# A change to a kernel

A Trainium2 kernel in raw Bass. Each change is traced through the code before it is run; then its result is given, and at the end why.

## The inputs

From the reference program:

~~~python
D_MODEL = 1024
BATCH = 1
SEQ = 128
DEPTH = 1
DEC_BATCH = 1
DEC_SEQ = 1024
PAST_LEN = 128
GRID_W = 64
CONV_WIDTH = D_MODEL // 2
MLSTM_HEADS = 4
MLSTM_DH = (D_MODEL // 2) // MLSTM_HEADS
MLSTM_W = MLSTM_HEADS * MLSTM_DH
MLSTM_CHUNK = 64
N_DIRS = 2
IN_COLS = 3 * CONV_WIDTH + 4 * MLSTM_W + 2 * N_DIRS * MLSTM_HEADS
PEER_HEADS = 8
PEER_DQ = 256
PEER_NKEYS = 128
PEER_N = PEER_NKEYS * PEER_NKEYS
PEER_TOPK = 16
PEER_BLOCK = 128
EPS = 1e-6
kernel_name = 'hymba_shortconv_bimlstm_peer_dit_step'
_drawn_inputs = setup_inputs
def setup_inputs(seed: int = 0) -> dict:
    key = jax.random.key(seed)
    ks = jax.random.split(key, 24)
    nrm = jax.random.normal
    D = D_MODEL
    f = jnp.float32
    return {
        'x_prompt': nrm(ks[0], (BATCH, SEQ, D), f),
        'x_sample': nrm(ks[1], (DEC_BATCH, DEC_SEQ, D), f),
        'state_C': 0.5 * nrm(ks[2], (DEC_BATCH, DEPTH, N_DIRS, MLSTM_HEADS, MLSTM_DH, MLSTM_DH), f),
        'state_n': 0.5 * nrm(ks[3], (DEC_BATCH, DEPTH, N_DIRS, MLSTM_HEADS, MLSTM_DH), f),
        'state_m': nrm(ks[4], (DEC_BATCH, DEPTH, N_DIRS, MLSTM_HEADS), f),
        'c': nrm(ks[5], (DEC_BATCH, D), f),
        'c_ctx': nrm(ks[6], (D,), f),
        'w_ada': 0.5 * D ** -0.5 * nrm(ks[7], (DEPTH, D, 6 * D), f),
        'b_ada': 0.01 * nrm(ks[8], (DEPTH, 6 * D), f),
        'g_norm1': 1.0 + 0.01 * nrm(ks[9], (DEPTH, D), f),
        'w_in': D ** -0.5 * nrm(ks[10], (DEPTH, D, IN_COLS), f),
        'b_igate': 0.1 * nrm(ks[11], (DEPTH, N_DIRS, MLSTM_HEADS), f),
        'b_fgate': 3.0 + 0.1 * nrm(ks[12], (DEPTH, N_DIRS, MLSTM_HEADS), f),
        'conv_w': 3.0 ** -0.5 * nrm(ks[13], (DEPTH, 3, CONV_WIDTH), f),
        'conv_b': 0.01 * nrm(ks[14], (DEPTH, CONV_WIDTH), f),
        'g_mlstm': 1.0 + 0.01 * nrm(ks[15], (DEPTH, MLSTM_HEADS, MLSTM_DH), f),
        'w_out': D ** -0.5 * nrm(ks[16], (DEPTH, D, D), f),
        'g_norm2': 1.0 + 0.01 * nrm(ks[17], (DEPTH, D), f),
        'peer_wq': D ** -0.5 * nrm(ks[18], (DEPTH, D, PEER_HEADS * PEER_DQ), f),
        'peer_k1': (PEER_DQ // 2) ** -0.5 * nrm(ks[19], (DEPTH, PEER_NKEYS, PEER_DQ // 2), f),
        'peer_k2': (PEER_DQ // 2) ** -0.5 * nrm(ks[20], (DEPTH, PEER_NKEYS, PEER_DQ // 2), f),
        'peer_u': D ** -0.5 * nrm(ks[21], (DEPTH, PEER_N, D), f),
        'peer_v': 0.3 * nrm(ks[22], (DEPTH, PEER_N, D), f),
        'g_final': 1.0 + 0.01 * nrm(ks[23], (D,), f),
    }
def setup_inputs(seed=0):
    import zlib
    import numpy as np
    out = dict(_drawn_inputs(seed))
    spreads = {}
    factors = {'state_C': 33.956,
     'state_n': 51.495,
     'state_m': 22.08,
     'g_norm1': 2.841,
     'conv_b': 44.738,
     'g_mlstm': 64.0,
     'g_norm2': 60.64,
     'g_final': 32.042}
    for name, (base, spread) in spreads.items():
        noise = np.random.default_rng([zlib.crc32(name.encode()), seed]).standard_normal(out[name].shape)
        drawn = base * np.exp(spread * noise) if base else spread * noise
        out[name] = __import__('jax').numpy.asarray(drawn.astype(out[name].dtype))
    for name, factor in factors.items():
        out[name] = (out[name] * factor).astype(out[name].dtype)
    return out
~~~

## The kernel

This version passes the check below. Parts that the changes do not touch are left out, as marked.

~~~python
from contextlib import ExitStack
import concourse.bass as bass
from concourse import mybir
ALU = mybir.AluOpType
ACT = mybir.ActivationFunctionType
F32 = mybir.dt.float32
U32 = mybir.dt.uint32
X = mybir.AxisListType.X
P = 128
D = 1024
KC = D // P
NT = 9
TOK = NT * P
BANK = 512
HEADS = 4
DH = 128
GRID = 64
PH = 8
TOPK = 16
KEYS = 128
EPS = 1e-6
LOW = -1.0e30
DROPPED = -3.0e38
KINDS = 7
CG, XG, BG, Q, K, V, OG = range(KINDS)
SPANS = [(0, 512), (512, 1024), (1024, TOK)]
def carry_wait(nc, t, engine):
    spot = t["carry"]
    if engine == "act":
        nc.scalar.copy(spot[:, 0:1], t["ident"][:, 0:1])
    elif engine == "pool":
        return nc.gpsimd.tensor_tensor(spot[:, 1:2], t["ident"][:, 0:1], t["ident"][:, 0:1], ALU.add)
    else:
        nc.vector.memset(spot[:, 2:3], 0.0)
def modulation_stage(nc, ctx, t, ident, hT, started):
    PIECES, SLOTS = 12, 4
    FIRST = 2 * D // BANK
    HS = 2
    with ExitStack() as own:
        def sb(name, shape):
            return own.enter_context(nc.sbuf_tensor(name, shape, F32))
        def sem(name):
            return ctx.enter_context(nc.semaphore(name))
        wada = sb("wada", [P, SLOTS, KC, BANK])
        cond, silu = sb("cond", [P, KC, 2]), sb("silu", [P, KC, 2])
        mod = sb("mod", [2, 6 * D])
        xt, ht = sb("xt", [P, SLOTS, D]), sb("ht", [P, HS, D])
        st = sb("st", [P, SLOTS, 4])
        gain, shift, g1 = sb("gain", [P, 2, D]), sb("shift", [P, 2, D]), sb("g1", [P, D])
        pick = sb("pick", [2, 2, P])
        ps_mod = [own.enter_context(nc.psum_tensor(f"ps_mod{j}", [P, BANK], F32)) for j in range(SLOTS)]
        ps = [own.enter_context(nc.psum_tensor(f"psn{j}", [P, 2 * BANK], F32)) for j in range(HS)]
        cond_in, bias_in, g1_in, spread = sem("cond_in"), sem("bias_in"), sem("g1_in"), sem("spread")
        piece_in = [sem(f"piece_in{j}") for j in range(SLOTS)]
        x_in = [sem(f"x_in{j}") for j in range(SLOTS)]
        piece_used, biased, silu_done = sem("piece_used"), sem("biased"), sem("silu_done")
        gain_read, shift_read, mod_out = sem("gain_read"), sem("shift_read"), sem("mod_out")
        meansq, rooted, normed = sem("meansq"), sem("rooted"), sem("normed")
        turned, evicted = sem("turned"), sem("evicted")
        with nc.Block() as block:
            @block.sync
            def _(sp):
                sp.dma_start(cond[:], t["cond"]).then_inc(cond_in, 16)
                sp.dma_start(mod[:], t["b_ada"].partition_broadcast(2)).then_inc(bias_in, 16)
                for j in range(FIRST):
                    sp.dma_start(wada[:, j], t["w_ada"][j]).then_inc(piece_in[j], 16)
                    if j == 1:
                        sp.dma_start(g1[:], t["g_norm1"].partition_broadcast(P)).then_inc(g1_in, 16)
                def load_x(i, j):
                    sp.wait_ge(normed, i * SLOTS + (j + 1))
                    sp.dma_start(xt[:, j], t["x"][i * SLOTS + j]).then_inc(x_in[j], 16)
                with sp.Fori(0, PIECES // SLOTS - 1) as i:
                    for j in range(SLOTS):
                        sp.wait_ge(piece_used, i * SLOTS + (j + 1))
                        sp.dma_start(wada[:, j], t["w_ada"][i * SLOTS + (j + FIRST)]).then_inc(piece_in[j], 16)
                        load_x(i, j)
                load_x(2, 0)
                sp.wait_ge(biased, PIECES)
                sp.dma_start(t["mod"], mod[:]).then_inc(mod_out, 16)
                sp.wait_ge(mod_out, 16)
            @block.gpsimd
            def _(pool):
                nc.gpsimd.memset(t["junk"][:, 0:1], 0.0).then_inc(normed, SLOTS)
                nc.gpsimd.memset(t["junk"][:, 1:2], 0.0).then_inc(turned, HS)
                nc.gpsimd.memset(t["junk"][:, 2:3], 0.0).then_inc(evicted, HS)
                nc.gpsimd.memset(ident[:], 1.0)
                nc.gpsimd.memset(pick[:], 1.0)
                pool.drain()
                nc.gpsimd.affine_select(out=pick[:], in_=pick[:], compare_op=ALU.is_equal, fill=0.0,
                                        base=0, pattern=[[-1, 2], [0, P]], channel_multiplier=1)
                pool.drain()
                nc.gpsimd.affine_select(out=ident[:], in_=ident[:], compare_op=ALU.is_equal, fill=0.0,
                                        base=0, pattern=[[-1, P]], channel_multiplier=1).then_inc(started, 1)
            @block.scalar
            def _(act):
                act.wait_ge(cond_in, 16)
                nc.scalar.activation(silu[:], cond[:], ACT.Silu).then_inc(silu_done, 1)
                for c in range(2):
                    act.wait_ge(spread, 2 * c + 2)
                    nc.scalar.copy(shift[:, c], ps[1][:]).then_inc(shift_read, 1)
                act.wait_ge(started, 1)
                def root_and_evict(i, j):
                    tile = i * SLOTS + j
                    act.wait_ge(meansq, tile + 1)
                    nc.scalar.activation(st[:, j, 2:3], st[:, j, 1:2], ACT.Sqrt).then_inc(rooted, 1)
                    act.drain()
                    act.wait_ge(turned, tile + (1 + HS))
                    carry_wait(nc, t, "act")
                    nc.scalar.copy(hT[:, :, bass.ts(tile, P)],
                                   ps[j % HS][:].rearrange("p (k n) -> p k n", k=KC)).then_inc(evicted, 1)
                with act.Fori(0, NT // SLOTS) as i:
                    for j in range(SLOTS):
                        root_and_evict(i, j)
                root_and_evict(2, 0)
            @block.tensor
            def _(pe):
                def multiply(i, j):
                    pe.wait_ge(piece_in[j], i * 16 + 16)
                    if not isinstance(i, int):
                        pe.wait_ge(biased, (i - 1) * SLOTS + (j + 1))
                    for k in range(KC):
                        last = nc.tensor.matmul(ps_mod[j][0:2, :], silu[:, k, :], wada[:, j, k, :], start=(k == 0),
                                                stop=(k == KC - 1))
                    last.then_inc(piece_used, 1)
                def turn(i, j):
                    pe.wait_ge(normed, i * SLOTS + (j + 1 + SLOTS))
                    pe.wait_ge(evicted, i * SLOTS + (j + 1))
                    for k in range(KC):
                        last = nc.tensor.transpose(ps[j % HS][:, k * P:(k + 1) * P],
                                                   ht[:, j % HS, k * P:(k + 1) * P], ident[:])
                    last.then_inc(turned, 1)
                pe.wait_ge(silu_done, 1)
                for j in range(FIRST):
                    multiply(0, j)
                pe.wait_ge(started, 1)
                pe.wait_ge(biased, FIRST)
                for c in range(2):
                    for slot, v in ((0, 1), (1, 0)):
                        if c:
                            pe.wait_ge((gain_read, shift_read)[slot], 1)
                        for a in range(2):
                            at = v * D + a * BANK
                            last = nc.tensor.matmul(ps[slot][:, a * BANK:(a + 1) * BANK], pick[:, c, :],
                                                    mod[:, at:at + BANK], start=True, stop=True)
                        last.then_inc(spread, 1)
                pe.wait_ge(gain_read, 2)
                pe.wait_ge(shift_read, 2)
                with pe.Fori(0, NT // SLOTS) as i:
                    for step, j in ((multiply, 0), (multiply, 1), (turn, 0), (multiply, 2), (turn, 1), (turn, 2),
                                    (multiply, 3), (turn, 3)):
                        step(i + 1 if step is multiply else i, j)
                turn(2, 0)
            @block.vector
            def _(dve):
                def bias(i, j):
                    dve.wait_ge(piece_used, i * SLOTS + (j + 1))
                    at = mod[:, j * BANK:(j + 1) * BANK] if isinstance(i, int) else \
                        mod[:, bass.ts(i * SLOTS + j, BANK)]
                    nc.vector.tensor_tensor(at, ps_mod[j][0:2, :], at, ALU.add).then_inc(biased, 1)
                def norm(i, j):
                    tile = i * SLOTS + j
                    s = j % HS
                    c = (tile + 7) // 8
                    dve.wait_ge(x_in[j], i * 16 + 16)
                    dve.wait_ge(turned, tile + 1)
                    nc.vector.tensor_tensor_reduce(out=ht[:, s], in0=xt[:, j], in1=xt[:, j], scale=1.0,
                                                   scalar=0.0, op0=ALU.mult, op1=ALU.add,
                                                   accum_out=st[:, j, 0:1])
                    dve.drain()
                    nc.vector.tensor_scalar(st[:, j, 1:2], st[:, j, 0:1], 1.0 / D, EPS, ALU.mult,
                                            ALU.add).then_inc(meansq, 1)
                    dve.wait_ge(rooted, tile + 1)
                    nc.vector.reciprocal(st[:, j, 3:4], st[:, j, 2:3])
                    dve.drain()
                    nc.vector.scalar_tensor_tensor(out=ht[:, s], in0=xt[:, j], scalar=st[:, j, 3:4],
                                                   in1=gain[:, c], op0=ALU.mult, op1=ALU.mult)
                    dve.drain()
                    nc.vector.tensor_tensor(ht[:, s], ht[:, s], shift[:, c], ALU.add).then_inc(normed, 1)
                dve.wait_ge(bias_in, 16)
                for j in range(FIRST):
                    bias(0, j)
                dve.wait_ge(g1_in, 16)
                for c in range(2):
                    dve.wait_ge(spread, 2 * c + 1)
                    nc.vector.scalar_tensor_tensor(out=gain[:, c], in0=ps[0][:], scalar=1.0, in1=g1[:],
                                                   op0=ALU.add, op1=ALU.mult).then_inc(gain_read, 1)
                dve.wait_ge(shift_read, 2)
                dve.drain()
                with dve.Fori(0, NT // SLOTS) as i:
                    for j in range(SLOTS):
                        norm(i, j)
                        bias(i + 1, j)
                norm(2, 0)
def mod_vector(t, cond, v):
    return t["mod"][cond, v * D:(v + 1) * D].partition_broadcast(P)
PROLOGUE = HANDED_ON = ("q", "v", "k")
BODY = ["ktok", "og", "vtok", "s", "u0", "a0", "cg", "kv0", "xg", "num0", "u1", "a1", "k", "kv1", "bg",
        "num1", "q", "v", "hT"]
NJ = len(BODY)
PROJ = {"cg": CG, "xg": XG, "bg": BG, "q": Q, "k": K, "v": V, "og": OG}
def region_of(name):
    return BODY.index(name) % 2
def left_out(h, name, region=None):
    if not isinstance(h, int) or h < HEADS - 1:
        return 0
    return sum(BODY.index(x) < BODY.index(name) and region in (None, region_of(x)) for x in HANDED_ON)
def job_done(h, name):
    return h * NJ + (len(PROLOGUE) + BODY.index(name) + 1 - left_out(h, name))
def region_free(h, name):
    r, j = region_of(name), BODY.index(name)
    before = sum(region_of(x) == r for x in PROLOGUE) + sum(region_of(x) == r for x in BODY[:j])
    return r, h * sum(region_of(x) == r for x in BODY) + (1 + before - left_out(h, name, r))
def region_free_first(name):
    return region_of(name), 1 + sum(region_of(x) == region_of(name) for x in PROLOGUE[:PROLOGUE.index(name)])
def evicted(h, name):
    r, value = region_free(h, name)
    return r, value + 1
def mixer_stage(nc, ctx, t, ident, hT, wo, gfin, wo_in, started):
    W = DH + 1
    with ExitStack() as own:
        def sb(name, shape):
            return own.enter_context(nc.sbuf_tensor(name, shape, F32))
        def sem(name):
            return ctx.enter_context(nc.semaphore(name))
# ... lines 225 to 249 left out
        ends, newm = sb("ends", [HEADS, 3, NT]), sb("newm", [HEADS, 2])
        def lent(tensor):
            return tensor[0:HEADS].rearrange("h c n -> h (c n)")
        gi, gf = [u[0:HEADS, :], y[0:HEADS, :]], [lent(qa), lent(kw)]
# ... lines 254 to 256 left out
        ps_cols = own.enter_context(nc.psum_tensor("psgc", [P, BANK], F32))
        region = [own.enter_context(nc.psum_tensor(f"region{r}", [P, 3 * BANK], F32)) for r in range(2)]
# ... lines 259 to 263 left out
        h_ready, rooted = sem("h_ready"), sem("h_rooted")
        meansq, state_in = sem("h_meansq"), [sem("state_in0"), sem("state_in1")]
# ... lines 266 to 271 left out
        def wait_evicted(eng, h, name):
            r, value = evicted(h, name)
            eng.wait_ge(free[r], value)
        def reg(name):
            return region[region_of(name)]
        def toks(name):
            return reg(name)[:, 0:TOK]
        def tiles(name):
            return reg(name)[:, 0:TOK].rearrange("p (c n) -> p c n", c=NT)
        def wide(name):
            return reg(name)[:].rearrange("p (b n) -> p b n", b=3)[:, :, 0:3 * W].rearrange(
                "p b (c n) -> p b c n", c=3)
        def wide_at(name, c):
            return reg(name)[:, (c // 3) * BANK + (c % 3) * W:(c // 3) * BANK + (c % 3 + 1) * W]
        with nc.Block() as block:
            @block.sync
            def _(sp):
                for tensor, name in ((wg, "w_gate"), (gb, "b_gate"), (m0, "m0")):
                    sp.dma_start(tensor[:], t[name]).then_inc(g_in, 16)
                def load_w(h, name):
                    sp.dma_start(w[:, PROJ[name]], t["w_in"][h, PROJ[name]]).then_inc(w_in[PROJ[name]], 16)
                def store_new(h, d):
                    sp.wait_ge(new_ready, h * 2 + (d + 1))
                    sp.dma_start(t["new_C"][d, h], new[:, d, 0:DH]).then_inc(new_out[d], 16)
                    sp.dma_start(t["new_n"][d, h], new[:, d, DH:W]).then_inc(new_out[d], 16)
                def store_mixed(h, g, name):
                    wait_evicted(sp, h, name)
                    sp.dma_start(t["cat"][:, :, g * HEADS + h, :].rearrange("n p c -> p n c"),
                                 mixed[:, g].rearrange("p (n c) -> p n c", n=NT)).then_inc(mixed_out[g], 16)
                for name in (*PROLOGUE, "og"):
                    load_w(0, name)
                sp.dma_start(conv[:], t["conv"]).then_inc(small_in, 16)
                sp.dma_start(gm[:], t["g_mlstm"]).then_inc(small_in, 16)
                sp.dma_start(states[:, 1], t["state"][0, 0]).then_inc(state_in[0], 16)
                for name in ("cg", "xg", "bg"):
                    load_w(0, name)
                for j, name in enumerate(PROLOGUE):
                    sp.wait_ge(jobs_done, j + 1)
                    load_w(1, name)
                sp.wait_ge(g_args, 2)
                sp.dma_start(t["new_m"], newm[:]).then_inc(g_out, 16)
                for h in range(HEADS):
                    for name in BODY:
                        to = h + (2 if name in HANDED_ON else 1)
                        if name in PROJ and to < HEADS:
                            sp.wait_ge(jobs_done, job_done(h, name))
                            load_w(to, name)
                        if name in ("bg", "hT"):
                            store_mixed(h, int(name == "hT"), name)
                        if name in ("kv0", "kv1"):
                            store_new(h, int(name[-1]))
                        elif name == "num0":
                            sp.wait_ge(jobs_done, job_done(h, "num0"))
                            sp.dma_start(states[:, NT - 1], t["state"][1, h]).then_inc(state_in[1], 16)
                        elif name == "num1" and h < HEADS - 1:
                            sp.wait_ge(jobs_done, job_done(h, "num1"))
                            sp.dma_start(states[:, 1], t["state"][0, h + 1]).then_inc(state_in[0], 16)
                        elif name == "bg" and h == HEADS - 1:
                            sp.wait_ge(jobs_done, job_done(h, "bg"))
                            for a in range(2):
                                sp.dma_start(wo[:, :, a * BANK:(a + 1) * BANK],
                                             t["w_out"][:, :, a * BANK:(a + 1) * BANK]).then_inc(wo_in[a], 16)
                            sp.dma_start(gfin, t["g_final"].partition_broadcast(P)).then_inc(wo_in[1], 16)
                sp.wait_ge(g_out, 16)
                for d in range(2):
                    sp.wait_ge(new_out[d], 32 + 32 * HEADS)
                    sp.wait_ge(mixed_out[d], 16 + 16 * HEADS)
            @block.gpsimd
            def _(pool):
                nc.gpsimd.memset(ones[:], 1.0)
                nc.gpsimd.memset(vtok[:, :, DH:W], 1.0).then_inc(free[1 - region_of("v")], 1)
                nc.gpsimd.memset(masks[:], 1.0)
                pool.drain()
                nc.gpsimd.affine_select(out=masks[:, 0], in_=masks[:, 0], compare_op=ALU.is_ge, fill=0.0,
                                        base=0, pattern=[[1, P]], channel_multiplier=-1)
                nc.gpsimd.affine_select(out=masks[:, 1], in_=masks[:, 1], compare_op=ALU.is_ge, fill=0.0,
                                        base=0, pattern=[[-1, P]], channel_multiplier=1)
                pool.drain()
                nc.gpsimd.memset(t["junk"][:, 0:1], 1.0).then_inc(g_masks, 1)
                for d in range(2):
                    nc.gpsimd.memset(t["junk"][:, 1 + d:2 + d], 1.0).then_inc(new_out[d], 32)
                    nc.gpsimd.memset(t["junk"][:, 3 + d:4 + d], 1.0).then_inc(mixed_out[d], 16)
            @block.tensor
            def _(pe):
# ... lines 356 to 383 left out
                    def take(name):
                        r, value = region_free(h, name)
                        pe.wait_ge(free[r], value)
                    def project_own(name):
                        project(name, h, region_free(h, name))
                    def project_next(name):
                        if not isinstance(h, int):
                            project(name, h + 1, region_free(h, name))
                    def turn(name, src):
                        for c in range(NT):
                            last = nc.tensor.transpose(tiles(name)[:, c], src[:, c * P:(c + 1) * P], ident[:])
                        last.then_inc(jobs_done, 1)
# ... lines 396 to 447 left out
                        last = nc.tensor.transpose(tiles("hT")[:, c], hsum[:, c, :], ident[:])
# ... lines 449 to 456 left out
            def _(act):
                EVICT = {"q": (qT, float(DH) ** -0.5), "k": (kT, 1.0), "v": (vT, 1.0)}
                def evict_first(name):
                    out, scale = EVICT[name]
                    act.wait_ge(jobs_done, PROLOGUE.index(name) + 1)
                    nc.scalar.activation(out[:], toks(name), ACT.Copy, scale=scale).then_inc(free[region_of(name)], 1)
                def gate_exps(d):
                    act.wait_ge(g_args, d + 1)
                    nc.scalar.activation(decay[:, d], decay[:, d], ACT.Exp)
                    nc.scalar.activation(em[:, d], em[:, d], ACT.Exp).then_inc(g_exp, 1)
# ... lines 467 to 482 left out
                    def evict(name, out, src, func=ACT.Copy, scale=1.0):
                        act.wait_ge(jobs_done, job_done(h, name))
                        nc.scalar.activation(out, src, func, scale=scale).then_inc(free[region_of(name)], 1)
                    def evict_next(name):
                        if not isinstance(h, int):
                            out, scale = EVICT[name]
                            evict(name, out[:], toks(name), scale=scale)
# ... lines 490 to 678 left out
                    nc.vector.scalar_tensor_tensor(out=mixed[:, 1], in0=toks("hT"), scalar=gm[:, bass.ds(h, 1)],
                                                   in1=og[:], op0=ALU.mult, op1=ALU.mult)\
# ... lines 681 to 684 left out
def peer_stage(nc, ctx, t, ident, wo, gfin, wo_in, started):
    RING = 8
    DIAG = 2
    UNIT = TOPK
    GROUP = 2
    GROUPS = UNIT // GROUP
    CHOOSE_AFTER, SOFTEN_AFTER = (2, 3, 4), 5
    TAKE_AFTER = 3
    MIX_UNITS, MIX_AFTER = (1, 2, 3, 4), 5
    NEXT_UNIT, RESIDUAL_AFTER, MODULATE_AFTER = 5, 5, 7
    TURN_UNIT, TURN_AFTER = 6, 3
    with ExitStack() as own:
        def sb(name, shape, dt=F32):
            return own.enter_context(nc.sbuf_tensor(name, shape, dt))
        def psum(name, shape):
            return own.enter_context(nc.psum_tensor(name, shape, F32))
        def sem(name):
            return ctx.enter_context(nc.semaphore(name))
# ... lines 703 to 708 left out
        gate1, gain, shift = sb("gate1", [P, D]), sb("gain2", [P, D]), sb("shift2", [P, D])
# ... lines 710 to 726 left out
        diag = sb("diag", [P, DIAG, P])
        st, next_st = sb("p_st", [P, 4]), sb("next_st", [P, 4])
# ... lines 729 to 732 left out
        x_in, cat_in, gate2_in = sem("next_x_in"), sem("cat_in"), sem("gate2_in")
        mixed, mix_read, next_meansq, next_rooted = sem("mixed"), sem("mix_read"), sem("n_meansq"), sem("n_rooted")
        normed, turned, h2T_ready, handed = sem("h2_ready"), sem("h2_turned"), sem("h2T_ready"), sem("handed")
# ... lines 736 to 743 left out
        U_T = PH * UNIT
        G_T = PH * GROUPS
        with nc.Block() as block:
            @block.sync
            def _(sp):
                sp.dma_start(cat, t["cat"][0]).then_inc(cat_in, 16)
                sp.dma_start(next_x[:], t["x"][0]).then_inc(x_in, 16)
                sp.dma_start(g2, t["g_norm2"].partition_broadcast(P)).then_inc(context_in, 16)
                for vector, v in ((gate1_c, 2), (gain_c, 4), (shift_c, 3)):
                    sp.dma_start(vector, mod_vector(t, 0, v)).then_inc(context_in, 16)
                sp.dma_start(wq[:, :, 0:2 * P], t["wq"][:, :, 0:2 * P]).then_inc(first_in, 16)
                sp.dma_start(keys[:], t["keys"]).then_inc(first_in, 16)
                for vector, v in ((gate1, 2), (gain, 4), (shift, 3)):
                    sp.dma_start(vector[:], mod_vector(t, 1, v)).then_inc(latent_in, 16)
                sp.dma_start(wq[:, :, 2 * P:], t["wq"][:, :, 2 * P:]).then_inc(fixed_in, 16)
                with sp.Fori(0, NT) as i:
                    sp.wait_ge(acc_read, i + 1)
                    sp.dma_start(gate2[:], t["mod"][(i + 7) // 8, 5 * D:6 * D].partition_broadcast(P))\
                        .then_inc(gate2_in, 16)
                    after = (i + 2) * (NT - 1) // NT
                    sp.wait_ge(handed, i + 1)
                    sp.dma_start(next_x[:], t["x"][after]).then_inc(x_in, 16)
                    sp.wait_ge(turned, i + 1)
                    sp.dma_start(cat, t["cat"][after]).then_inc(cat_in, 16)
                    sp.wait_ge(y_ready, i + 1)
                    sp.dma_start(t["y"][i], x1[:]).then_inc(y_out, 16)
                sp.wait_ge(y_out, 16 + 16 * NT)
            @block.gpsimd
            def _(pool):
                nc.gpsimd.iota(iota[:], pattern=[[1, TOPK]], base=0, channel_multiplier=0,
                               allow_small_or_imprecise_dtypes=True)
                nc.gpsimd.memset(t["junk"][:, 0:1], 0.0).then_inc(carried, 1)
                nc.gpsimd.memset(t["junk"][:, 1:2], 0.0).then_inc(summed, RING)
                pool.drain()
                nc.gpsimd.memset(t["junk"][:, 2:3], 0.0).then_inc(y_out, 16)
                nc.gpsimd.memset(t["junk"][:, 3:4], 0.0).then_inc(acc_read, 1)
                with pool.Fori(0, NT) as i:
                    for h in range(PH):
                        for k in range(UNIT):
                            if k % GROUP == 0:
                                pool.wait_ge(chosen, i * PH + (h + 1))
                                pool.wait_ge(summed, i * U_T + (h * UNIT + k + GROUP))
                                pool.sem_inc(carried, 1)
                            nc.gpsimd.indirect_dma_start(
                                out=uv[:, k % RING, :], out_offset=None, in_=t["uv"],
                                in_offset=bass.IndirectOffsetOnAxis(ap=expert[:, h % 2, k:k + 1], axis=0),
                            ).then_inc(rows_in[k % RING], 16)
# ... lines 791 to 820 left out
                def turn(n):
                    pe.wait_ge(normed, n + 1)
                    if not isinstance(n, int):
                        pe.wait_ge(h2T_ready, n)
                    for k in range(KC):
                        last = nc.tensor.transpose(ps_t[:, k * P:(k + 1) * P], next_h[:, k * P:(k + 1) * P], ident[:])
                    last.then_inc(turned, 1)
# ... lines 828 to 857 left out
            def _(act):
                def query(i, h):
                    act.wait_ge(q_done, i * PH + (h + 1))
                    if h or not isinstance(i, int):
                        act.wait_ge(chosen, i * PH + h)
                    nc.scalar.copy(qs[:], ps_q[:]).then_inc(q_copied, 1)
                def scores(i, h):
                    act.wait_ge(s_done, i * PH + (h + 1))
                    nc.scalar.copy(sc[:], ps_s[:]).then_inc(s_copied, 1)
                def soften(i, h):
                    act.wait_ge(chosen, i * PH + (h + 1))
                    nc.scalar.activation(ex[:, h % 2], best[:], ACT.Exp, bias=low[:],
                                         accum_out=z[:, h % 2:h % 2 + 1]).then_inc(softened, 1)
                def root_next(n):
                    act.wait_ge(next_meansq, n + 1)
                    nc.scalar.activation(next_st[:, 2:3], next_st[:, 1:2], ACT.Sqrt).then_inc(next_rooted, 1)
                def evict_h2T(n):
                    act.wait_ge(turned, n + 1)
                    nc.scalar.copy(h2T[:], ps_t[:].rearrange("p (k n) -> p k n", k=KC)).then_inc(h2T_ready, 1)
                root_next(0)
                evict_h2T(0)
                query(0, 0)
                scores(0, 0)
                soften(0, 0)
                with act.Fori(0, NT) as i:
                    for h in range(PH):
                        for g in range(GROUPS):
                            ks = slice(g * GROUP, (g + 1) * GROUP)
                            act.wait_ge(dotted, i * G_T + (h * GROUPS + g + 1))
                            nc.scalar.activation(gelu[:, h % 2, ks], dot[:, h % 2, ks], ACT.Gelu).then_inc(gelued, 1)
                            act.wait_ge(weighed, i * G_T + (h * GROUPS + g + 1))
                            for k in range(g * GROUP, (g + 1) * GROUP):
                                act.wait_ge(summed, i * U_T + (h * UNIT + k + 1 + RING - DIAG))
                                nc.scalar.activation(diag[:, k % DIAG, :], ident[:], ACT.Copy,
                                                     scale=wt[:, h % 2, k:k + 1]).then_inc(diagonal, 1)
                            if g == 0:
                                query(i, h + 1)
                            if g == 1:
                                scores(i, h + 1)
                            if g == SOFTEN_AFTER:
                                soften(i, h + 1)
                            if h == NEXT_UNIT and g == RESIDUAL_AFTER + 1:
                                root_next(i + 1)
                            if h == TURN_UNIT and g == TURN_AFTER + 1:
                                evict_h2T(i + 1)
                    act.wait_ge(p_meansq, i + 1)
                    nc.scalar.activation(st[:, 2:3], st[:, 1:2], ACT.Sqrt).then_inc(p_rooted, 1)
            @block.vector
            def _(dve):
                def choose_halves(i, h):
                    dve.drain()
                    dve.wait_ge(s_copied, i * PH + (h + 1))
                    carry_wait(nc, t, "dve")
                    nc.vector.max(val[:, 0, 0:8], sc[:, 0])
                    nc.vector.max(val[:, 1, 0:8], sc[:, 1])
# ... lines 913 to 922 left out
                def choose_sums(i, h):
# ... lines 924 to 928 left out
                    if not (isinstance(i, int) and h == 0):
                        dve.wait_ge(softened, i * PH + h)
                        carry_wait(nc, t, "dve")
                    nc.vector.max(best[:, 0:8], cand)
                    dve.drain()
# ... lines 934 to 967 left out
                def residual(n, gate1):
                    dve.wait_ge(mixed, n * 2 + 2)
                    nc.vector.tensor_tensor(next_h[:], mix[:], gate1, ALU.mult).then_inc(mix_read, 1)
                    dve.drain()
                    dve.wait_ge(x_in, n * 16 + 16)
                    nc.vector.tensor_tensor(next_x[:], next_x[:], next_h[:], ALU.add)
                    dve.drain()
# ... lines 975 to 977 left out
                    nc.vector.tensor_scalar(next_st[:, 1:2], next_st[:, 0:1], 1.0 / D, EPS, ALU.mult, ALU.add)\
                        .then_inc(next_meansq, 1)
                def modulate(n, gain, shift):
                    dve.wait_ge(next_rooted, n + 1)
                    nc.vector.reciprocal(next_st[:, 3:4], next_st[:, 2:3])
# ... lines 983 to 985 left out
                    dve.drain()
                    nc.vector.tensor_tensor(next_h[:], next_h[:], shift, ALU.add).then_inc(normed, 1)
                dve.wait_ge(y_out, 16)
                dve.wait_ge(context_in, 4 * 16)
# ... lines 990 to 994 left out
                CHOICE = (choose_halves, choose_sums, choose_experts)
# ... lines 996 to 1035 left out
def build(nc, t):
    with ExitStack() as ctx:
        def sb(name, shape):
            return ctx.enter_context(nc.sbuf_tensor(name, shape, F32))
        ident = sb("ident", [P, P])
        t["junk"], t["tock"], t["carry"] = sb("junk", [P, 8]), sb("tock", [P, 2]), sb("carry", [P, 3])
        t["ident"] = ident
        started = ctx.enter_context(nc.semaphore("started"))
        place = sb("hT_then_w_out", [P, KC * TOK])
        hT = place[:].rearrange("p (k n) -> p k n", k=KC)
        wo = place[:, 0:KC * D].rearrange("p (k n) -> p k n", k=KC)
        gfin = place[:, KC * D:(KC + 1) * D]
        wo_in = [ctx.enter_context(nc.semaphore(f"wo_in{a}")) for a in range(2)]
# ... lines 1049 to 1051 left out
def layouts(i):
    import numpy as np
    a = {k: np.asarray(v) for k, v in i.items()}
    w_in = a["w_in"][0]
    def spread(g):
        wide = np.zeros(g.shape[:-1] + (32,), g.dtype)
        wide[..., :HEADS] = g
        return wide.reshape(g.shape[:-2] + (P,))
    out = {
# ... lines 1061 to 1064 left out
        "g_norm1": a["g_norm1"][0], "g_norm2": a["g_norm2"][0], "g_final": a["g_final"],
# ... lines 1066 to 1078 left out
OUTS = {"y": (NT, P, D), "new_C": (2, HEADS, DH, DH), "new_n": (2, HEADS, DH, 1), "new_m": (HEADS, 2)}
SCRATCH = {"mod": (2, 6 * D), "cat": (NT, P, 2 * HEADS, P)}
def kernel(**inputs):
# ... lines 1082 to 1085 left out
    t = {k: nc.dram_tensor(f"in_{k}", a.shape, F32, kind="ExternalInput").ap() for k, a in arrays.items()}
    t.update({k: nc.dram_tensor(f"out_{k}", s, F32, kind="ExternalOutput").ap() for k, s in OUTS.items()})
    t.update({k: nc.dram_tensor(f"scratch_{k}", s, F32).ap() for k, s in SCRATCH.items()})
# ... lines 1089 to 1095 left out
~~~

## The check

Each version is built for the chip and then run in the instruction-level simulator with its race detector on. The run must end, and the outputs must be finite and agree with the reference within bounds. A version can fail by a data race, a semaphore race, a deadlock, NaN or inf, wrong values, a read of memory that it has not written, or a refusal by the build. The simulator fills memory that was never written with NaN and refuses most reads of bytes that still belong to an earlier tile.

## Change 1, to the kernel above

~~~diff
--- before.py
+++ after.py
@@ -35,59 +35,70 @@
 def modulation_stage(nc, ctx, t, ident, hT, started):
     PIECES, SLOTS = 12, 4
     FIRST = 2 * D // BANK
-    HS = 2
+    FULL, MODS = 2, 3
+    ROWS = 3 * 32 + 2
+    HALF = KC // 2
     with ExitStack() as own:
         def sb(name, shape):
             return own.enter_context(nc.sbuf_tensor(name, shape, F32))
+        def psum(name, shape):
+            return own.enter_context(nc.psum_tensor(name, shape, F32))
         def sem(name):
             return ctx.enter_context(nc.semaphore(name))
         wada = sb("wada", [P, SLOTS, KC, BANK])
         cond, silu = sb("cond", [P, KC, 2]), sb("silu", [P, KC, 2])
-        mod = sb("mod", [2, 6 * D])
-        xt, ht = sb("xt", [P, SLOTS, D]), sb("ht", [P, HS, D])
-        st = sb("st", [P, SLOTS, 4])
-        gain, shift, g1 = sb("gain", [P, 2, D]), sb("shift", [P, 2, D]), sb("g1", [P, D])
-        pick = sb("pick", [2, 2, P])
-        ps_mod = [own.enter_context(nc.psum_tensor(f"ps_mod{j}", [P, BANK], F32)) for j in range(SLOTS)]
-        ps = [own.enter_context(nc.psum_tensor(f"psn{j}", [P, 2 * BANK], F32)) for j in range(HS)]
-        cond_in, bias_in, g1_in, spread = sem("cond_in"), sem("bias_in"), sem("g1_in"), sem("spread")
+        mod = sb("mod", [P, PIECES, P])
+        xt, square, st = sb("xt", [P, NT, D]), sb("square", [P, D]), sb("st", [P, NT, 4])
+        g1, gain, shift = sb("g1", [P, KC]), sb("gain", [P, KC, 2]), sb("shift", [P, KC, 2])
+        diag = sb("rstd_diag", [P, FULL, P])
+        ps_mod, ps_col = [psum(f"ps_mod{j}", [P, BANK]) for j in range(MODS)], psum("ps_col", [P, FIRST, P])
+        ps = [psum(f"psn{j}", [P, KC, P]) for j in range(FULL)]
+        cond_in, bias_in, g1_in = sem("cond_in"), sem("bias_in"), sem("g1_in")
         piece_in = [sem(f"piece_in{j}") for j in range(SLOTS)]
-        x_in = [sem(f"x_in{j}") for j in range(SLOTS)]
-        piece_used, biased, silu_done = sem("piece_used"), sem("biased"), sem("silu_done")
-        gain_read, shift_read, mod_out = sem("gain_read"), sem("shift_read"), sem("mod_out")
-        meansq, rooted, normed = sem("meansq"), sem("rooted"), sem("normed")
-        turned, evicted = sem("turned"), sem("evicted")
+        x_in = [sem(f"x_in{i}") for i in range(NT)]
+        mod_zeroed, ps_zeroed, silu_done = sem("mod_zeroed"), sem("ps_zeroed"), sem("silu_done")
+        piece_used, biased, columns_done = sem("piece_used"), sem("biased"), sem("columns_done")
+        gain_ready, meansq, rooted, scaled = sem("gain_ready"), sem("meansq"), sem("rooted"), sem("scaled")
+        turned, low_evicted, high_evicted = sem("turned"), sem("low_evicted"), sem("high_evicted")
+        mod_out = sem("mod_out")
+        def condition(i):
+            return min(i, 1)
+        def place(i, k):
+            return hT[:, k, i * P:(i + 1) * P]
         with nc.Block() as block:
             @block.sync
             def _(sp):
                 sp.dma_start(cond[:], t["cond"]).then_inc(cond_in, 16)
-                sp.dma_start(mod[:], t["b_ada"].partition_broadcast(2)).then_inc(bias_in, 16)
-                for j in range(FIRST):
-                    sp.dma_start(wada[:, j], t["w_ada"][j]).then_inc(piece_in[j], 16)
-                    if j == 1:
-                        sp.dma_start(g1[:], t["g_norm1"].partition_broadcast(P)).then_inc(g1_in, 16)
-                def load_x(i, j):
-                    sp.wait_ge(normed, i * SLOTS + (j + 1))
-                    sp.dma_start(xt[:, j], t["x"][i * SLOTS + j]).then_inc(x_in[j], 16)
-                with sp.Fori(0, PIECES // SLOTS - 1) as i:
-                    for j in range(SLOTS):
-                        sp.wait_ge(piece_used, i * SLOTS + (j + 1))
-                        sp.dma_start(wada[:, j], t["w_ada"][i * SLOTS + (j + FIRST)]).then_inc(piece_in[j], 16)
-                        load_x(i, j)
-                load_x(2, 0)
+                def load_piece(j):
+                    if j >= SLOTS:
+                        sp.wait_ge(piece_used, j - SLOTS + 1)
+                    sp.dma_start(wada[:, j % SLOTS], t["w_ada"][j]).then_inc(piece_in[j % SLOTS], 16)
+                def load_x(i):
+                    sp.dma_start(xt[:, i], t["x"][i]).then_inc(x_in[i], 16)
+                load_piece(0)
+                load_piece(1)
+                sp.dma_start(g1[:], t["g_norm1"]).then_inc(g1_in, 16)
+                load_x(0)
+                sp.wait_ge(mod_zeroed, 1)
+                b_rows = t["b_ada"].rearrange("(j q n) -> q j n", q=4, n=P)
+                for q in range(4):
+                    sp.dma_start(mod[32 * q:32 * q + 2], b_rows[q].partition_broadcast(2)).then_inc(bias_in, 16)
+                load_piece(2)
+                load_x(1)
+                load_piece(3)
+                for i in range(2, NT):
+                    load_x(i)
+                for j in range(FIRST, PIECES):
+                    load_piece(j)
                 sp.wait_ge(biased, PIECES)
-                sp.dma_start(t["mod"], mod[:]).then_inc(mod_out, 16)
-                sp.wait_ge(mod_out, 16)
+                mod_rows = t["mod"].rearrange("c (j q n) -> q c j n", q=4, n=P)
+                for q in range(4):
+                    sp.dma_start(mod_rows[q], mod[32 * q:32 * q + 2]).then_inc(mod_out, 16)
+                sp.wait_ge(mod_out, 64)
             @block.gpsimd
             def _(pool):
-                nc.gpsimd.memset(t["junk"][:, 0:1], 0.0).then_inc(normed, SLOTS)
-                nc.gpsimd.memset(t["junk"][:, 1:2], 0.0).then_inc(turned, HS)
-                nc.gpsimd.memset(t["junk"][:, 2:3], 0.0).then_inc(evicted, HS)
+                nc.gpsimd.memset(mod[:], 0.0).then_inc(mod_zeroed, 1)
                 nc.gpsimd.memset(ident[:], 1.0)
-                nc.gpsimd.memset(pick[:], 1.0)
-                pool.drain()
-                nc.gpsimd.affine_select(out=pick[:], in_=pick[:], compare_op=ALU.is_equal, fill=0.0,
-                                        base=0, pattern=[[-1, 2], [0, P]], channel_multiplier=1)
                 pool.drain()
                 nc.gpsimd.affine_select(out=ident[:], in_=ident[:], compare_op=ALU.is_equal, fill=0.0,
                                         base=0, pattern=[[-1, P]], channel_multiplier=1).then_inc(started, 1)
@@ -95,102 +106,119 @@
             def _(act):
                 act.wait_ge(cond_in, 16)
                 nc.scalar.activation(silu[:], cond[:], ACT.Silu).then_inc(silu_done, 1)
-                for c in range(2):
-                    act.wait_ge(spread, 2 * c + 2)
-                    nc.scalar.copy(shift[:, c], ps[1][:]).then_inc(shift_read, 1)
-                act.wait_ge(started, 1)
-                def root_and_evict(i, j):
-                    tile = i * SLOTS + j
-                    act.wait_ge(meansq, tile + 1)
-                    nc.scalar.activation(st[:, j, 2:3], st[:, j, 1:2], ACT.Sqrt).then_inc(rooted, 1)
-                    act.drain()
-                    act.wait_ge(turned, tile + (1 + HS))
-                    carry_wait(nc, t, "act")
-                    nc.scalar.copy(hT[:, :, bass.ts(tile, P)],
-                                   ps[j % HS][:].rearrange("p (k n) -> p k n", k=KC)).then_inc(evicted, 1)
-                with act.Fori(0, NT // SLOTS) as i:
-                    for j in range(SLOTS):
-                        root_and_evict(i, j)
-                root_and_evict(2, 0)
+                def root(i):
+                    act.wait_ge(meansq, i + 1)
+                    nc.scalar.activation(st[:, i, 2:3], st[:, i, 1:2], ACT.Sqrt).then_inc(rooted, 1)
+                def evict_low(i):
+                    act.wait_ge(turned, i + 1)
+                    c = condition(i)
+                    for k in range(HALF):
+                        last = nc.scalar.activation(place(i, k), ps[i % FULL][:, k], ACT.Identity,
+                                                    bias=shift[:, k, c:c + 1], scale=gain[:, k, c:c + 1])
+                    last.then_inc(low_evicted, 1)
+                for i in range(FULL):
+                    root(i)
+                act.wait_ge(gain_ready, 1)
+                for i in range(NT):
+                    evict_low(i)
+                    if i + FULL < NT:
+                        root(i + FULL)
             @block.tensor
             def _(pe):
-                def multiply(i, j):
-                    pe.wait_ge(piece_in[j], i * 16 + 16)
-                    if not isinstance(i, int):
-                        pe.wait_ge(biased, (i - 1) * SLOTS + (j + 1))
+                def multiply(j):
+                    pe.wait_ge(piece_in[j % SLOTS], 16 * (j // SLOTS) + 16)
+                    if j >= MODS:
+                        pe.wait_ge(biased, j - MODS + 1)
                     for k in range(KC):
-                        last = nc.tensor.matmul(ps_mod[j][0:2, :], silu[:, k, :], wada[:, j, k, :], start=(k == 0),
-                                                stop=(k == KC - 1))
+                        for q in range(4):
+                            last = nc.tensor.matmul(ps_mod[j % MODS][32 * q:32 * q + 2, 0:P], silu[:, k, :],
+                                                    wada[:, j % SLOTS, k, q * P:(q + 1) * P],
+                                                    start=(k == 0), stop=(k == KC - 1))
                     last.then_inc(piece_used, 1)
-                def turn(i, j):
-                    pe.wait_ge(normed, i * SLOTS + (j + 1 + SLOTS))
-                    pe.wait_ge(evicted, i * SLOTS + (j + 1))
+                def turn(i):
+                    pe.wait_ge(scaled, i + 1)
+                    if i >= FULL:
+                        pe.wait_ge(low_evicted, i - FULL + 1)
+                        pe.wait_ge(high_evicted, i - FULL + 1)
                     for k in range(KC):
-                        last = nc.tensor.transpose(ps[j % HS][:, k * P:(k + 1) * P],
-                                                   ht[:, j % HS, k * P:(k + 1) * P], ident[:])
+                        last = nc.tensor.matmul(ps[i % FULL][:, k], xt[:, i, k * P:(k + 1) * P], diag[:, i % FULL],
+                                                start=True, stop=True)
                     last.then_inc(turned, 1)
+                pe.wait_ge(ps_zeroed, MODS)
                 pe.wait_ge(silu_done, 1)
+                multiply(0)
+                multiply(1)
+                turn(0)
+                multiply(2)
+                turn(1)
+                multiply(3)
                 for j in range(FIRST):
-                    multiply(0, j)
-                pe.wait_ge(started, 1)
-                pe.wait_ge(biased, FIRST)
-                for c in range(2):
-                    for slot, v in ((0, 1), (1, 0)):
-                        if c:
-                            pe.wait_ge((gain_read, shift_read)[slot], 1)
-                        for a in range(2):
-                            at = v * D + a * BANK
-                            last = nc.tensor.matmul(ps[slot][:, a * BANK:(a + 1) * BANK], pick[:, c, :],
-                                                    mod[:, at:at + BANK], start=True, stop=True)
-                        last.then_inc(spread, 1)
-                pe.wait_ge(gain_read, 2)
-                pe.wait_ge(shift_read, 2)
-                with pe.Fori(0, NT // SLOTS) as i:
-                    for step, j in ((multiply, 0), (multiply, 1), (turn, 0), (multiply, 2), (turn, 1), (turn, 2),
-                                    (multiply, 3), (turn, 3)):
-                        step(i + 1 if step is multiply else i, j)
-                turn(2, 0)
+                    pe.wait_ge(biased, j + 1)
+                    last = nc.tensor.transpose(ps_col[:, j, 0:ROWS], mod[0:ROWS, j, :], ident[0:ROWS, 0:ROWS])
+                last.then_inc(columns_done, 1)
+                for i in range(FULL, NT):
+                    turn(i)
+                    multiply(i + FIRST - FULL)
+                for j in range(NT + FIRST - FULL, PIECES):
+                    multiply(j)
             @block.vector
             def _(dve):
-                def bias(i, j):
-                    dve.wait_ge(piece_used, i * SLOTS + (j + 1))
-                    at = mod[:, j * BANK:(j + 1) * BANK] if isinstance(i, int) else \
-                        mod[:, bass.ts(i * SLOTS + j, BANK)]
-                    nc.vector.tensor_tensor(at, ps_mod[j][0:2, :], at, ALU.add).then_inc(biased, 1)
-                def norm(i, j):
-                    tile = i * SLOTS + j
-                    s = j % HS
-                    c = (tile + 7) // 8
-                    dve.wait_ge(x_in[j], i * 16 + 16)
-                    dve.wait_ge(turned, tile + 1)
-                    nc.vector.tensor_tensor_reduce(out=ht[:, s], in0=xt[:, j], in1=xt[:, j], scale=1.0,
-                                                   scalar=0.0, op0=ALU.mult, op1=ALU.add,
-                                                   accum_out=st[:, j, 0:1])
-                    dve.drain()
-                    nc.vector.tensor_scalar(st[:, j, 1:2], st[:, j, 0:1], 1.0 / D, EPS, ALU.mult,
+                def bias(j):
+                    dve.wait_ge(piece_used, j + 1)
+                    nc.vector.tensor_tensor(mod[0:ROWS, j, :], ps_mod[j % MODS][0:ROWS, 0:P], mod[0:ROWS, j, :],
+                                            ALU.add).then_inc(biased, 1)
+                def scale(i):
+                    dve.wait_ge(x_in[i], 16)
+                    nc.vector.tensor_tensor_reduce(out=square[:], in0=xt[:, i], in1=xt[:, i], scale=1.0,
+                                                   scalar=0.0, op0=ALU.mult, op1=ALU.add, accum_out=st[:, i, 0:1])
+                    dve.drain()
+                    nc.vector.tensor_scalar(st[:, i, 1:2], st[:, i, 0:1], 1.0 / D, EPS, ALU.mult,
                                             ALU.add).then_inc(meansq, 1)
-                    dve.wait_ge(rooted, tile + 1)
-                    nc.vector.reciprocal(st[:, j, 3:4], st[:, j, 2:3])
-                    dve.drain()
-                    nc.vector.scalar_tensor_tensor(out=ht[:, s], in0=xt[:, j], scalar=st[:, j, 3:4],
-                                                   in1=gain[:, c], op0=ALU.mult, op1=ALU.mult)
-                    dve.drain()
-                    nc.vector.tensor_tensor(ht[:, s], ht[:, s], shift[:, c], ALU.add).then_inc(normed, 1)
-                dve.wait_ge(bias_in, 16)
-                for j in range(FIRST):
-                    bias(0, j)
+                    dve.wait_ge(rooted, i + 1)
+                    nc.vector.reciprocal(st[:, i, 3:4], st[:, i, 2:3])
+                    dve.drain()
+                    if i >= FULL:
+                        dve.wait_ge(turned, i - FULL + 1)
+                    nc.vector.tensor_scalar(diag[:, i % FULL], ident[:], st[:, i, 3:4], None,
+                                            ALU.mult).then_inc(scaled, 1)
+                def evict_high(i):
+                    dve.wait_ge(turned, i + 1)
+                    c = condition(i)
+                    for k in range(HALF, KC):
+                        last = nc.vector.tensor_scalar(place(i, k), ps[i % FULL][:, k], gain[:, k, c:c + 1],
+                                                       shift[:, k, c:c + 1], ALU.mult, ALU.add)
+                    last.then_inc(high_evicted, 1)
+                for j in range(MODS):
+                    nc.vector.memset(ps_mod[j][:, 0:P], 0.0).then_inc(ps_zeroed, 1)
+                dve.wait_ge(started, 1)
+                dve.wait_ge(bias_in, 64)
+                bias(0)
+                bias(1)
+                scale(0)
+                bias(2)
+                scale(1)
+                bias(3)
                 dve.wait_ge(g1_in, 16)
-                for c in range(2):
-                    dve.wait_ge(spread, 2 * c + 1)
-                    nc.vector.scalar_tensor_tensor(out=gain[:, c], in0=ps[0][:], scalar=1.0, in1=g1[:],
-                                                   op0=ALU.add, op1=ALU.mult).then_inc(gain_read, 1)
-                dve.wait_ge(shift_read, 2)
+                dve.wait_ge(columns_done, 1)
+                for j in range(2):
+                    ks = slice(4 * j, 4 * j + 4)
+                    column = ps_col[:, j, :].rearrange("p (q r) -> p q r", r=32)[:, :, 0:2]
+                    nc.vector.tensor_copy(shift[:, ks], column)
+                for j in range(2):
+                    ks = slice(4 * j, 4 * j + 4)
+                    column = ps_col[:, 2 + j, :].rearrange("p (q r) -> p q r", r=32)[:, :, 0:2]
+                    nc.vector.scalar_tensor_tensor(out=gain[:, ks], in0=column, scalar=1.0,
+                                                   in1=g1[:, ks].unsqueeze(2).to_broadcast([P, 4, 2]),
+                                                   op0=ALU.add, op1=ALU.mult)
                 dve.drain()
-                with dve.Fori(0, NT // SLOTS) as i:
-                    for j in range(SLOTS):
-                        norm(i, j)
-                        bias(i + 1, j)
-                norm(2, 0)
+                nc.vector.memset(t["carry"][:, 2:3], 0.0).then_inc(gain_ready, 1)
+                for i in range(NT):
+                    evict_high(i)
+                    if i + FULL < NT:
+                        scale(i + FULL)
+                        bias(i + FIRST)
+                for j in range(NT + FIRST - FULL, PIECES):
+                    bias(j)
 def mod_vector(t, cond, v):
     return t["mod"][cond, v * D:(v + 1) * D].partition_broadcast(P)
 PROLOGUE = HANDED_ON = ("q", "v", "k")
@@ -1062,7 +1090,7 @@
         "cond": np.stack([a["c_ctx"], a["c"][0]]).reshape(2, KC, P).transpose(2, 1, 0),
         "w_ada": a["w_ada"][0].reshape(KC, P, 12, 512).transpose(2, 1, 0, 3),
         "b_ada": a["b_ada"][0],
-        "g_norm1": a["g_norm1"][0], "g_norm2": a["g_norm2"][0], "g_final": a["g_final"],
+        "g_norm1": a["g_norm1"][0].reshape(KC, P).T, "g_norm2": a["g_norm2"][0], "g_final": a["g_final"],
         "w_in": w_in[:, :3584].reshape(KC, P, KINDS, HEADS, P)[:, :, [1, 2, 0, 3, 4, 5, 6]].transpose(3, 2, 1, 0, 4),
         "w_gate": spread(w_in[:, 3584:].reshape(KC, P, 4, HEADS)).transpose(1, 0, 2),
         "b_gate": spread(np.stack([a["b_igate"][0], a["b_fgate"][0]]).reshape(4, HEADS))[:, None],
~~~

### Trace

1. The diff, hunk by hunk.
 - Constants: `HS` becomes `FULL=2`, `MODS=3`, `ROWS=98`, `HALF=4`.
 - Buffers: `mod` is [P,12,128], `xt` holds nine tiles, and `square` and `diag` are new. `ht` and `pick` go. `g1`, `gain` and `shift` become per-partition columns.
 - PSUM: three `ps_mod`, one `ps_col`, two `ps`.
 - Semaphores: nine `x_in`; new `mod_zeroed`, `ps_zeroed`, `columns_done`, `gain_ready`, `scaled`, `low_evicted`, `high_evicted`.
 - sync: bias rows go to partitions 32q and 32q+1 (and come back to DRAM from there), and all loads are unrolled.
 - gpsimd: zeroes `mod`; the presets go.
 - scalar: roots, and evicts k 0..3 with scale and bias.
 - tensor: four column-tile products per k, matmul by `diag` as the turn, and four transposes into `ps_col`.
 - vector: zeroes PSUM, bias, scale, columns, evicts k 4..7.
 - layouts: `g_norm1` becomes [P,KC].

2. Space. PSUM: `ps_mod` 3 banks, `ps_col` 4*128*4 = 2048 B or 1 bank, `ps` 8*128*4 = 4096 B or 2 banks each. 3+1+4 = 8 banks, exactly full. SBUF: `wada` 64 KiB, `xt` 36 KiB, `mod` 6 KiB, `square` 4 KiB, `diag` 1 KiB, `hT` 36 KiB, small ones. This is about 148 KiB, well below 208 KiB. Stage semaphores go from 23 to 30.

3. Layout of `mod`. Piece j covers columns 512j..512j+511, and `wada[:, j % SLOTS, k, q*P:(q+1)*P]` is column 512j+128q+n. Both rearranges use "(j q n)" with q=4, n=128, j=12, matching. `b_rows[q]` is [12,128], broadcast to [2,12,128], equal to `mod[32*q:32*q+2]`. `mod_rows[q]` is also [2,12,128]. Addresses agree in both directions.

4. Who writes the 98 rows that `bias` reads? Rows 32q and 32q+1 of `ps_mod` come from matmul, the rest from `memset(ps_mod[j][:, 0:P], 0.0)`. In `mod` the rest come from the Pool memset. PE waits `ps_zeroed >= 3`. sync waits `mod_zeroed` before the bias DMAs, and DVE waits `bias_in >= 64`, the full sum of four DMAs. DVE also waits `started`, after a Pool drain. Filler rows compute 0+0 for every piece, so no NaN reaches the transposes.

5. Does interleaving q inside k break accumulation? At k=0 four `start=True` matmuls hit one bank at output partitions 0, 32, 64, 96; at k=1..7 they add. The Trainium skill, "PSUM — Partial Sum Buffer", states that a start clears bits on the bank times only the quadrants written, and that groups in different quadrants are independent. M=2 stays inside one quadrant, and inactive rows keep their data, which is the zero fill. The q=1 start leaves quadrant 0's bits set. Partition 96 is a listed column-tile start, and all four products use the same row tile. The groups survive.

6. Reuse of `ps_mod` and `wada`. `multiply(3)` waits `biased >= 1` (slot 0), `multiply(4)` waits 2 (slot 1), `multiply(11)` waits 9 (slot 2, last read by bias(8)). `load_piece(4)` waits `piece_used >= 1`; `load_piece(11)` waits 8. Piece waits are 16, 32, 48 on each slot, and a slot's second DMA is issued only after the first was consumed, so no two DMAs share a semaphore in flight. The count on the last matmul covers the earlier ones, since matmuls complete in program order.

7. Opening order, searched for a cycle. PE: m0, m1, turn0, m2, turn1, m3. DVE: b0, b1, scale0, b2, scale1, b3. turn0 needs `scaled 1`, which needs `rooted 1`; ACT does root(0) as soon as `meansq 1`. b2 needs m2, behind turn0; b3 needs m3, behind turn1, which needs scale1. Transpose j waits `biased` j+1, up to 4. DVE then waits `columns_done`. ACT waits `gain_ready` only after two roots. All advance.

8. Steady loop. DVE i=0: evict_high(0) needs `turned 1`; scale(2) needs `rooted 3`; ACT gives it after evict_low(0); then bias(4). PE turn(2) needs `scaled 3`, low 1, high 1, all before bias(4); multiply(4) follows with 2+4-2=4. Middle i=3: scale(5), bias(7) against turn(5), multiply(7). i=6: scale(8), bias(10) against turn(8), multiply(10). Then i=7 and 8 only evict, and range(11,12) gives bias(11) and multiply(11). sync waits `biased` 12, reached. No trip lacks its partner.

9. Overwrites of `diag` and `ps`. scale(i) waits `turned >= i-1`, so turn(i-2) has read the slot. turn(i) waits both eviction counts at i-1, covering tile i-2. Could ACT and DVE collide in `ps`? k 0..3 is bytes 0..2047, one bank; k 4..7 is the other. The eviction count sits on the last of four instructions of a strict FIFO engine. PE meanwhile writes other `ps` banks or `ps_mod`.

10. Does PE see `xt` and `ident` without its own waits? `xt[:, i]` is ordered through `x_in[i]` on DVE and `scaled`; `ident` through `started` on DVE and `scaled`. The removed PE and ACT waits on `started` protected nothing else printed here: in this stage ACT no longer reads `ident`.

11. Arithmetic. Matmul gives out[d,tok] = x[tok,d]*rstd[tok]. `ps_col[:, j, 0:98]` is the transpose of [98,128] against a 98x98 identity. The view r=32, 0:2 reads columns 32q, 32q+1, up to 97, all written. k = 4j+q matches feature 128k+p. Pieces 0,1 are shift and 2,3 are scale, as v=0 and v=1 were. gain = (1+scale)*g1, with g1 [P,KC] from reshape(KC,P).T. Eviction computes scale*x+bias. `condition` gives 0 for tile 0 and 1 for 1..8, equal to (tile+7)//8.

12. Same-engine reads on DVE. st column 0 to 1 has a drain; reciprocal to the pointer scalar has a drain; gain and shift have a drain before the `carry` memset that signals ACT. `square` is only overwritten by the same engine, with a `dve.drain()` between the writes. Every vector instruction has at most one PSUM tensor input, and all tensor operands start at partition 0. ACT's dropped `carry_wait` only wrote `carry[:, 0:1]`, and no printed code reads it.

13. Stage end. DVE now writes half of `hT`. The mixer's sync starts DMAs at once into reused space, while the passing version's last PE turn and ACT eviction had no in-stage waiter, so the block end must order all engines. DVE's last work precedes that end too. `mod` in DRAM is complete at `mod_out >= 64`.

14. Weighing. No printed line yields a fault. The riskiest access is the four accumulations interleaved in one bank, with a 98-row read over zero fill; the quadrant-wise clearing and `pe.wait_ge(ps_zeroed, MODS)` close it. Remaining risk is builder acceptance of the broadcast of a 2-D view, the `unsqueeze` operand and the partition-96 output. The forecast is a pass.

Verdict before the run: it passes the check (chance of passing: 80 in 100).

### Result

The version passed the check. It also gave the right result on a Trainium2 chip.

## Why change 1 passed

A near version failed with a data race:

~~~text
PsumBankConflict: PSUM bank conflict (core 0): DVE READ(ps_mod) and the earlier PE WRITE(ps_mod) both use PSUM bank 0, partitions 0-31, and nothing orders them: the earlier instruction is PE instruction #57 and engine DVE is only synchronized with PE instructions through #32.
Prior Instruction I-230 :  PE Matmult out=[dt.float32@ps_mod_set+128:[[512, 2], [1, 128]]] in=[dt.float32@wada_set+7168:[[16384, 128], [1, 128]], dt.float32@silu_set+12:[[16, 128], [1, 2]]] start_tensor_calc=False stop_tensor_calc=False tile_size=(128, 32) tile_position=(0, 0) 
[cut]
~~~

From that version to this one (the hunks that bear on the fault; 5 others are left out):

~~~diff
--- before.py
+++ after.py
@@ -36,5 +36,5 @@
     PIECES, SLOTS = 12, 4
     FIRST = 2 * D // BANK
-    FULL = 3
+    FULL, MODS = 2, 3
     ROWS = 3 * 32 + 2
     HALF = KC // 2
@@ -52,5 +52,5 @@
         g1, gain, shift = sb("g1", [P, KC]), sb("gain", [P, KC, 2]), sb("shift", [P, KC, 2])
         diag = sb("rstd_diag", [P, FULL, P])
-        ps_mod, ps_col = psum("ps_mod", [P, SLOTS, P]), psum("ps_col", [P, FIRST, P])
+        ps_mod, ps_col = [psum(f"ps_mod{j}", [P, BANK]) for j in range(MODS)], psum("ps_col", [P, FIRST, P])
         ps = [psum(f"psn{j}", [P, KC, P]) for j in range(FULL)]
         cond_in, bias_in, g1_in = sem("cond_in"), sem("bias_in"), sem("g1_in")
@@ -128,9 +128,9 @@
                 def multiply(j):
                     pe.wait_ge(piece_in[j % SLOTS], 16 * (j // SLOTS) + 16)
-                    if j >= SLOTS:
-                        pe.wait_ge(biased, j - SLOTS + 1)
+                    if j >= MODS:
+                        pe.wait_ge(biased, j - MODS + 1)
                     for k in range(KC):
                         for q in range(4):
-                            last = nc.tensor.matmul(ps_mod[32 * q:32 * q + 2, j % SLOTS, :], silu[:, k, :],
+                            last = nc.tensor.matmul(ps_mod[j % MODS][32 * q:32 * q + 2, 0:P], silu[:, k, :],
                                                     wada[:, j % SLOTS, k, q * P:(q + 1) * P],
                                                     start=(k == 0), stop=(k == KC - 1))
@@ -167,5 +166,5 @@
                 def bias(j):
                     dve.wait_ge(piece_used, j + 1)
-                    nc.vector.tensor_tensor(mod[0:ROWS, j, :], ps_mod[0:ROWS, j % SLOTS, :], mod[0:ROWS, j, :],
+                    nc.vector.tensor_tensor(mod[0:ROWS, j, :], ps_mod[j % MODS][0:ROWS, 0:P], mod[0:ROWS, j, :],
                                             ALU.add).then_inc(biased, 1)
                 def scale(i):
~~~

The place most easily broken is `bias(j)` reading `ps_mod` while PE already runs the next piece. `multiply(1)` waits for no `biased` count, so it may overlap `bias(0)`.

The near version had `psum("ps_mod", [P, SLOTS, P])`: 4 x 128 x 4 = 2048 bytes, all four slots in one bank. Its message names the pair. DVE is synchronized through PE #32, the 8 x 4 = 32 matmuls of piece 0. PE #57 writes `ps_mod_set+128`, slot 1, with `wada_set+7168` and `silu_set+12`: piece 1, k=6, q=0. The columns differ, but the bank and partitions 0-31 are the same.

Here `psum(f"ps_mod{j}", [P, BANK])` gives each of three slots its own 2048-byte bank. Piece 1 writes bank slot 1 while `bias(0)` reads slot 0. The first return to slot 0 is `multiply(3)`, which waits `biased >= 1`; in general `pe.wait_ge(biased, j - MODS + 1)` puts `bias(j-3)` before `multiply(j)`, and `piece_used` orders the read after the write. Lowering `FULL` from 3 to 2 pays for the banks: 1+1+6 becomes 3+1+4, both 8.

The deciding rule, in the message and in the Trainium skill's "PSUM — Partial Sum Buffer", is that two engines must be ordered by bank and quadrant, not by address.

The trace in hindsight. The forecast was right. Steps 2 and 6 decided it: three separate `ps_mod` banks and a `biased` wait before each slot returns. Neither says outright that DVE's read overlaps PE's next piece and is safe only because the banks differ; step 14 ranked the accumulation groups as the riskiest access instead.

Step 13 is false in "the passing version's last PE turn and ACT eviction had no in-stage waiter": ACT waits `turned` at 8 + 3 = 11, which is preset 2 plus nine turns. Only the last two evictions had no wait on their own `evicted` count: the highest wait on `evicted` is 8 + 1 = 9, which is preset 2 plus seven evictions. That step's block-end ordering rested on inference, and the mixer lines are partly left out.

The result settles the doubts about the broadcast of a 2-D view, the `unsqueeze` operand and the output at partition 96.

To carry over. When an accumulator in PSUM is split into slots that PE fills while DVE reads another, add up the bytes to see whether the slots share a bank, then check that the reuse wait counts whole-bank slots.
